# Two-layer modulated transformer with FFNs, differential attention and gated linear recurrence

A Trainium2 kernel in Tile, and a series of changes to it. Each change is traced through the code, then its result is given.

The kernel runs two layers, each an FFN, a token mixer (differential attention in layer 0, a two-direction gated recurrence in layer 1) and a second FFN, over 768 tokens of width 1024; the last FFN and layer 1's output covers 512. `Jobs` streams weights and stored head outputs through `raw` tiles in one fixed queue, and `split` on ScalarE and VectorE turns each into a high and a low F32R part, so that TensorE forms the products with them in the three passes of `PASSES`. `J.limit`, `J.load_limit` and the gates bound how far conversion and loading run ahead, while `Ticker` and `Events` interleave attention, scan or norm steps with the matmuls. Normalised activations and the first `TAIL` heads' outputs take turns in `hT` tiles, residuals stay in `x` and, across the mixers, in `x_d`, sublayer outputs gather in `y`, and head outputs pass through `on_d` in DRAM. Tile dependencies and slot releases order the engines.

## The inputs

The reference program's inputs, by name, type and shape:

~~~text
x: float32 [1, 512, 1024]
c: float32 [1, 1024]
ctx: float32 [1, 256, 1024]
c_ctx: float32 [1024]
w_mod: float32 [2, 1024, 9216]
b_mod: float32 [2, 9216]
norm_g: float32 [2, 6, 1024]
ffn_w_in: float32 [2, 2, 1024, 5632]
ffn_w_out: float32 [2, 2, 2816, 1024]
da_w_qkv: float32 [1, 1024, 3072]
da_lambda: float32 [1, 4, 64]
da_subln: float32 [1, 128]
da_w_o: float32 [1, 1024, 1024]
hg_w_in: float32 [1, 1024, 5120]
hg_lower_bound: float32 [2, 2, 1024]
hg_norm: float32 [1, 128]
hg_w_o: float32 [1, 1024, 1024]
gqa_w_qkv: float32 [0, 1024, 1536]
gqa_q_norm: float32 [0, 128]
gqa_k_norm: float32 [0, 128]
gqa_w_o: float32 [0, 1024, 1024]
~~~

## The kernel

This version passes the check below. Parts that the changes do not touch are left out, as marked.

~~~python
import bisect
import math
from contextlib import ExitStack
from functools import partial
from itertools import chain
import concourse.bass as bass
import concourse.tile as tile
from concourse import mybir
from concourse._compat import with_exitstack
F32 = mybir.dt.float32
F32R = mybir.dt.float32r
U32 = mybir.dt.uint32
AF = mybir.ActivationFunctionType
ALU = mybir.AluOpType
AX = mybir.AxisListType
PSUM = bass.MemoryType.PSUM
DRAM = bass.MemoryType.DRAM
P = 128
D = 1024
KC = D // P
NLAT = 512
NCTX = 256
NTOK = NLAT + NCTX
LT = NLAT // P
CT = NCTX // P
NT = LT + CT
DFF = 2816
FC = DFF // P
EPS = 1e-6
HEADS = 8
TAIL = 5
NPAIR = HEADS // 2
LAM_INIT = 0.8 - 0.6 * math.exp(-0.3 * 0)
GROUPS = [(0, 1), (1, 3), (4, 3), (7, 3), (10, 3), (13, 3), (16, 3), (19, 3)]
# ... lines 35 to 60 left out
):
    nc = tc.nc
    ctx.enter_context(tc.manual_schedule())
    def pool(name, bufs=1, space=None, side=None):
        kw = {}
        if space is not None:
            kw["space"] = space
        if side is not None:
            kw["side"] = side
        return tc.tile_pool(name=name, bufs=bufs, reuse_waits="tile", **kw)
    dram = ctx.enter_context(tc.tile_pool(name="dram", bufs=1, space=DRAM))
# ... lines 72 to 76 left out
    def tmp(shape, dtype=F32):
        return cur["tmp"].tile(shape, dtype, tag="tmp", name="tmp")
# ... lines 79 to 81 left out
    def ps_mm(shape):
        return mmp.tile(shape, F32, tag="mm", name="mm")
    def ps_tp(shape):
        return tpp.tile(shape, F32, tag="tp", name="tp")
    def ps_gv(shape):
        return gvp.tile(shape, F32, tag="gv", name="gv")
    x_d = dram.tile([NT, P, D], F32, name="x_d")
    gg_d = [dram.tile([2, D], F32, name=f"gg_d{i}") for i in range(6)]
    on_d = [[dram.tile([P, NTOK], F32, name=f"on_d{l}_{h}") for h in range(HEADS)] for l in range(2)]
    st_d = {
        (p, w): dram.tile([4, 2, 2, 32, NTOK], F32, name=f"st_d{p}{w}") for p in range(NPAIR) for w in "qk"
    }
    ident = per.tile([P, P], F32, name="ident")
    ones = per.tile([P, 1], F32, name="ones")
    epsc = per.tile([P, 1], F32, name="epsc")
    halfc = per.tile([P, 1], F32, name="halfc")
    cs = per.tile([P, KC, 2], F32, name="cs")
    pick = per.tile([P, 2, 32], F32, name="pick")
    bm = per.tile([P, 2, 9, KC], F32, name="bm")
    ng = per.tile([P, 2, 6, KC], F32, name="ng")
    modF = per.tile([P, 2, 9, KC, 2], F32, name="modF")
    Af = per.tile([P, 6, KC, 2], F32, name="Af")
    GGf = per.tile([P, 6, 2, KC], F32, name="GGf")
    craw = sm.tile([P, KC, 2], F32, name="craw", bufs=1)
# ... lines 106 to 113 left out
    class Jobs:
        def __init__(self):
# ... lines 116 to 125 left out
            self.units = []
        def add(self, key, src, shape, use, gate=None, unit=False):
            self.pos[key] = len(self.jobs)
            if gate is not None:
                self.gates[len(self.jobs)] = gate
            if unit:
                self.units.append(len(self.jobs))
            self.jobs.append((key, src, shape, use))
        def load_to(self, n):
            while self.loaded < min(n, len(self.jobs), self.load_limit):
                key, src, shape, _ = self.jobs[self.loaded]
                r = rawp.tile(shape, F32, tag="raw", name="raw")
                nc.sync.dma_start(out=r, in_=src)
                self.raws[self.loaded] = r
                self.loaded += 1
        def upto(self, n):
            n = min(n, self.limit, len(self.jobs))
            while self.done < n and self.gates.get(self.done, True) in self.open:
                self.load_to(self.done + 1)
                key, _, _, use = self.jobs[self.done]
                self.res[key] = use(self.raws.pop(self.done))
                self.done += 1
                self.load_to(self.done + 3)
        def look(self, key, ahead):
            j = bisect.bisect_right(self.units, self.pos[key]) + ahead - 1
            self.upto(self.units[min(j, len(self.units) - 1)] + 1)
        def need(self, key, ahead=0):
            self.upto(self.pos[key] + 1)
            if ahead:
                self.look(key, ahead)
            return self.res.pop(key)
    J = Jobs()
    def split(dst_hi, dst_lo, src):
        nc.scalar.copy(out=dst_hi, in_=src)
        nc.vector.tensor_tensor(out=dst_lo, in0=src, in1=dst_hi.bitcast(F32), op=ALU.subtract)
    def conv_unit(raw):
        n = raw.shape
        hl = hlp.tile([P, 2] + list(n[1:]), F32R, tag="hl", name="hl")
        split(hl[:, 0], hl[:, 1], raw)
        return hl
    def conv_wo(raw):
        hl = cur["wo"].tile([P, 2, D], F32R, tag="wo", name="wo")
        split(hl[:, 0], hl[:, 1], raw)
        return hl
    def conv_on(l, h):
        def use(raw):
            n = NTOK if l == 0 else NLAT
            o = cur["oT"][:, h] if h < TAIL else cur["fp"].tile([P, 2, NTOK], F32R, tag="a", name="oa", bufs=3)
            split(o[:, 0, :n], o[:, 1, :n], raw)
            return o
        return use
    class Mods:
        def __init__(self):
            self.steps = iter(())
            self.left = 0
            self.loaded = []
            self.queue = []
            self.now = 0
            self.credit = 0.0
            self.busy = False
            self.g = None
# ... lines 187 to 201 left out
        def load(self):
            if self.todo:
# ... lines 204 to 206 left out
                r = pl.tile([P, D], F32, tag=tag, name="mw", bufs={"mr": 2, "a": 3, "wo": 3}[tag])
# ... lines 208 to 231 left out
        def chunks(self):
            for (l, part) in self.parts:
                nm = 1 if l == 1 and part >= 5 else 2
                for h in range(2):
                    while self.busy:
                        yield False
                    acc = cur["fp"].tile([P, 2, 512], F32, tag="acc", name="acc", bufs=1)
# ... lines 239 to 256 left out
        def after(self, n, fn):
            self.queue.append((self.now + n, fn))
# ... lines 259 to 278 left out
        def evac(self, g):
            self.ge = tmp([P, 256])
            nc.vector.tensor_copy(self.ge, g[:, 0:256])
# ... lines 282 to 305 left out
        def gains(self, g, si):
            nc.tensor.transpose(g[0:16, 0:128], GGf[:, si].rearrange("p m c -> p (m c)"), ident)
            gt = sm.tile([16, P], F32, tag="gt", name="gt", bufs=1)
            nc.vector.tensor_copy(gt, g[0:16, 0:128])
            nc.gpsimd.dma_start(out=gg_d[si].rearrange("m (c p) -> (m c) p", p=P), in_=gt)
            self.g = None
        def pace(self, slots):
            self.credit = min(self.credit + self.left / max(slots, 1), 2.5)
            self.burst = 1
            while self.credit >= 1.0 and next(self.steps, False):
                self.credit -= 1.0
                self.burst += 1
        def due(self):
            self.now += 1
            ready = [f for n, f in self.queue if n <= self.now]
            self.queue = [e for e in self.queue if e[0] > self.now]
            for f in ready:
                f()
    M = Mods()
    def load_gg(si):
        g = []
        for m in range(2):
            g.append(cur["mr"].tile([P, D], F32, tag="mr", name="gg"))
            nc.gpsimd.dma_start(out=g[m], in_=gg_d[si][m:m + 1, :].to_broadcast([P, D]))
        return g
    def rstd_of(src, halves=False):
        junk = tmp([P, D])
        ms = sm.tile([P, 1], F32, tag="ms", name="ms")
        parts = [slice(0, 512), slice(512, D)] if halves else [slice(0, D)]
        for i, sl in enumerate(parts):
            acc = ms if i == 0 else sm.tile([P, 1], F32, tag="ms2", name="ms2", bufs=2)
# ... lines 337 to 339 left out
        r = sm.tile([P, 1], F32, tag="rs", name="rs")
# ... lines 341 to 343 left out
    class Ticker:
        def __init__(self):
            self.gen = None
            self.acc = 0.0
            self.every = 1.0
            self.now = 0.0
            self.due = []
        def later(self, delay, fn):
            self.due.append((self.now + delay, fn))
            self.due.sort(key=lambda e: e[0])
        def __call__(self, cost):
            self.now += cost
            while self.due and self.due[0][0] <= self.now:
                self.due.pop(0)[1]()
            self.acc += cost
            while self.acc >= self.every:
                self.acc -= self.every
                if self.gen is not None and next(self.gen, self) is self:
                    self.gen = None
        def finish(self):
            while self.due:
                self.due.pop(0)[1]()
            if self.gen is not None:
                for _ in self.gen:
                    pass
            self.gen = None
    class Events:
        def __init__(self, events, scale=1):
            self.events = sorted(((i * scale, f) for i, f in events), key=lambda e: e[0])
            self.n = 0
        def __call__(self, cost=None):
            self.n += 1
            while self.events and (cost is None or self.events[0][0] <= self.n):
                self.events.pop(0)[1]()
    class Boundary:
        def __init__(self, si, y, xt, gg, nxt, nt, last=False, spill=False):
            self.si, self.y, self.xt, self.gg, self.nxt, self.nt = si, y, xt, gg, nxt, nt
            self.last, self.spill = last, spill
            self.r = {}
# ... lines 383 to 387 left out
            self.look = {}
        def stage_a(self, t):
            y = self.y
            self.r[t] = rstd_of(y[:, t], self.last and t == self.nt - 1)
            self.yg[t] = tmp([P, D])
            nc.vector.tensor_tensor(out=self.yg[t], in0=y[:, t], in1=self.gg[0 if t < LT else 1], op=ALU.mult)
        def stage_b(self, t):
            yg, xt = self.yg[t], self.xt
            halves = self.last and t == self.nt - 1
            for sl in [slice(0, 512), slice(512, D)] if halves else [slice(0, D)]:
                nc.vector.scalar_tensor_tensor(
                    out=xt[:, t, sl], in0=yg[:, sl], scalar=self.r[t], in1=xt[:, t, sl], op0=ALU.mult, op1=ALU.add)
                if self.last:
                    nc.sync.dma_start(out=out[t * P:(t + 1) * P, sl], in_=xt[:, t, sl])
        def stage_n(self, t):
            self.r2[t] = rstd_of(self.xt[:, t])
            if self.spill:
                nc.scalar.dma_start(out=x_d[t], in_=self.xt[:, t])
        def stage_c(self, t):
            nc.scalar.activation(out=self.y[:, t], in_=self.xt[:, t], func=AF.Copy, scale=self.r2[t])
        def tail(self, emit_tile, extra={}):
            n = self.nt
            A, Bs, N, C = self.stage_a, self.stage_b, self.stage_n, self.stage_c
            for t in range(n):
                end = t == n - 1
                ev = list(extra.get(t, ()))
                if t >= 1:
                    ev.append((3, lambda t=t: A(t - 1)))
                if t >= 2:
                    ev.append((1, lambda t=t: Bs(t - 2)))
                if t >= 2 and not self.last:
                    ev.append((7, lambda t=t: N(t - 2)))
                if t >= 3 and not self.last and not (end and n == NT):
                    ev.append((2, lambda t=t: C(t - 3)))
                if end and n == LT and not self.last:
                    ev.append((8, lambda: Bs(n - 2)))
                if end and n == NT:
                    ev += [(0, lambda: self.advance(1)), (5, lambda: self.advance(2))]
                emit_tile(t, Events(ev, 2 if end and self.last else 1), end and self.last)
            if self.last:
                Bs(n - 2)
                A(n - 1)
                Bs(n - 1)
            elif n == NT:
                self.advance(3)
                Bs(4)
                C(2)
                C(3)
                A(5)
                self.rest = {1: [(N, 4), (Bs, 5)], 2: [(C, 4)], 3: [(N, 5)], 4: [(C, 5)]}
            else:
                C(1)
                N(2)
                self.advance(1)
                A(3)
                self.advance(2)
                C(2)
                self.rest = {-1: [(Bs, 3)], 0: [(N, 3)], 1: [(C, 3)]}
        def advance(self, n):
            if self.hT is None:
                self.hT = new_hT()
# ... lines 449 to 470 left out
        def stream(self, mm):
            self.advance(2)
            self.flush(-1)
            for j in range(2 * self.nt):
                self.advance(j + self.look.get(j, 3))
                mm(j // 4, (2 * (j % 4), 2 * (j % 4) + 1))
                self.flush(j)
        def flush(self, j):
            for f, t in self.rest.get(j, ()):
                f(t)
    def new_hT():
        return per.tile([P, KC, 2, NTOK], F32R, tag="hT", name="hT")
    PASSES = ((0, 0), (0, 1), (1, 0))
    def mm_k(ps_ap, w, mv, k, nk=KC):
        for i, (a, b) in enumerate(PASSES):
            nc.tensor.matmul(
                out=ps_ap, lhsT=w[a], rhs=mv[b],
                start=(k == 0 and i == 0), stop=(k == nk - 1 and i == 2))
    def proj_banks(blocks, tick=None):
        for k in range(KC):
            for i, (u, v) in enumerate(PASSES):
                for w, ps, hT, a, b in blocks:
                    nc.tensor.matmul(out=ps, lhsT=w[:, u, k], rhs=hT[:, k, v, a:b],
                                     start=(k == 0 and i == 0), stop=(k == KC - 1 and i == 2))
            if tick:
                tick(3 * sum(e[4] - e[3] for e in blocks) / 2400.0)
    def proj(w, hT, pt, a, b, tick=None):
        for k in range(KC):
            mm_k(pt, (w[:, 0, k], w[:, 1, k]), (hT[:, k, 0, a:b], hT[:, k, 1, a:b]), k)
            if tick:
                tick(3 * (b - a) / 2400.0)
    limits = {}
    def unit_src(ap, k=KC):
        return ap.rearrange("p (k f) -> p k f", k=k)
    def add_ffn(l, i):
        for c in range(FC):
            for gu in range(2):
                J.add(("w", l, i, c, gu), unit_src(w_in[l, i, c, gu]), [P, KC, P], conv_unit, unit=True)
            J.add(("wo", l, i, c), w_out[l, i, c * P:(c + 1) * P, :], [P, D], conv_wo,
                  gate=(l, i, [c0 for c0, n in GROUPS if c0 <= c < c0 + n][0]))
        limits["ffn", l, i] = len(J.jobs) + 3
    add_ffn(0, 0)
    for p in range(NPAIR):
# ... lines 514 to 518 left out
    def add_o(l, tag, wsrc):
        n = NTOK if l == 0 else NLAT
        def on(h):
            J.add((tag + "on", h), on_d[l][h][:, :n], [P, n], conv_on(l, h))
        def wo(h):
            J.add((tag + "wo", h), wsrc[h * P:(h + 1) * P, :], [P, D], conv_unit if h < TAIL else conv_wo, unit=h < TAIL)
        for h in range(TAIL):
            on(h)
            wo(h)
        limits[tag + "o"] = len(J.jobs)
        for h in range(TAIL, HEADS):
            wo(h)
        for h in range(TAIL, HEADS):
            on(h)
    limits["da"] = len(J.jobs)
    add_o(0, "d", da_wo)
    limits["dao2"] = len(J.jobs) + 3
    add_ffn(0, 1)
    add_ffn(1, 0)
    for h in range(HEADS):
        if h % 2 == 0:
            for kh in range(2):
                J.add(("hi", h // 2, kh), unit_src(hg_i[h // 2, kh], 4), [P, 4, 256], conv_unit, unit=True)
        for kd in range(4):
            J.add(("hw", h, kd), unit_src(hg_w[h, kd]), [P, KC, P], conv_unit, unit=True)
    limits["hg"] = len(J.jobs)
    add_o(1, "h", hg_wo)
    limits["hgo2"] = len(J.jobs) + 3
    add_ffn(1, 1)
    def out_tile(t, aT, wos, y, firstg, tick=None, small=False):
        n = len(aT)
        po = None if small else ps_mm([P, D])
        for half in ((0,), (1,)) if small else ((0, 1),):
            if small:
                po = ps_tp([P, 512])
            for ci in range(n):
                for pi, (u, v) in enumerate(PASSES):
                    for hh in half:
                        nc.tensor.matmul(
                            out=po if small else po[:, hh * 512:(hh + 1) * 512],
                            lhsT=aT[ci][:, u, t * P:(t + 1) * P],
                            rhs=wos[ci][:, v, hh * 512:(hh + 1) * 512],
                            start=(ci == 0 and pi == 0), stop=(ci == n - 1 and pi == 2))
                    if tick:
                        tick(0.214 * len(half))
            if isinstance(tick, Events) and half[-1] == 1:
                tick()
            sl = slice(half[0] * 512, (half[-1] + 1) * 512)
            dst = y[:, t, sl]
            src = po if small else po[:, sl]
            if firstg and small:
                nc.scalar.copy(out=dst, in_=src)
            elif firstg:
                nc.vector.tensor_copy(dst, src)
            else:
                nc.vector.tensor_tensor(out=dst, in0=dst, in1=src, op=ALU.add)
    def ffn(l, i, fp, xt, B0, nt, nxt, mods, last=False, spill=False):
        si = 3 * l + 2 * i
        width = nt * P
        y = None
        gg = None
# ... lines 580 to 582 left out
        def halves(ap):
            return ap.rearrange("p (b c) -> p b c", b=2)[:, :, 0:NTOK // 2]
        def chunk(w, ps):
            if nt == LT:
                proj(w, hT, ps, 0, NLAT)
            else:
                proj_banks([(w, ps[:, b], hT, 384 * b, 384 * b + 384) for b in range(2)])
        def flat(ap, like):
            return ap[:, :width].rearrange("p (b c) -> p b c", b=2) if len(like.shape) == 3 else ap[:, :width]
        J.open.add((l, i, 0))
        for gi, (c0, gn) in enumerate(GROUPS):
            aT = []
            wos = []
            for c in range(c0, c0 + gn):
# ... lines 597 to 603 left out
                    def fetch(_):
                        ws.append(J.need(("w", l, i, c, 1)))
# ... lines 606 to 609 left out
                    def part(w, ps, b, ks):
                        sl = slice(256 * b, 256 * b + 256)
                        for k in ks:
                            mm_k(ps[:, sl], (w[:, 0, k], w[:, 1, k]), (B0.hT[:, k, 0, sl], B0.hT[:, k, 1, sl]), k)
                    late = []
                    def mm(b, ks):
                        part(wg, pg, b, ks)
                        if late:
                            part(ws[0], pu, *late.pop())
                        late.append((b, ks))
                        if b == 1 and ks[0] == 0 and mods:
                            M.start(mods, [(cur["mr"], "mr")] * 2)
                        if b == nt // 2 - 1 and ks[0] == 4:
                            J.look(("w", l, i, c, 1), 1)
# ... lines 624 to 652 left out
                a = fp.tile([P, 2, NTOK], F32R, tag="a", name="a", bufs=3)
# ... lines 654 to 662 left out
        B = Boundary(si, y, xt, gg, nxt, nt, last, spill)
        B.tail(lambda t, T, small: out_tile(t, aT, wos, y, False, T, small))
        return B
    def open_ffn(st, i):
        cur["tmp"] = st.enter_context(pool(f"tmp{i}", 4))
        cur["mr"] = st.enter_context(pool(f"mr{i}", 2))
        cur["wo"] = st.enter_context(pool(f"wo{i}", 3))
        cur["fp"] = st.enter_context(pool(f"ffn{i}"))
        return cur["fp"]
    def y_tile():
        return cur["y"].tile([P, NT, D], F32, tag="y", name="y")
    with ExitStack() as st:
# ... lines 675 to 677 left out
        xt = fp.tile([P, NT, D], F32, tag="x", name="xt")
        B0 = Boundary(None, y0, xt, None, 0, NT)
        def load_x(t):
            src = x[t * P:(t + 1) * P, :] if t < LT else xc[(t - LT) * P:(t - LT + 1) * P, :]
            nc.sync.dma_start(out=xt[:, t], in_=src)
# ... lines 683 to 688 left out
        N_, C_ = B0.stage_n, B0.stage_c
        for t in range(2):
            load_x(t)
            N_(t)
            C_(t)
        M.start([(0, 0), (0, 1)], [(cur["mr"], "mr")] * 2 + [(fp, "a")] * 3 + [(cur["wo"], "wo")] * 3, wide)
        J.limit = limits["ffn", 0, 0]
        J.load_to(2)
        for t in range(2, NT):
# ... lines 698 to 700 left out
        B = ffn(0, 0, fp, xt, B0, NT, 1, [(0, q) for q in range(2, 8)], spill=True)
        first = (ps_mm([P, D]), ps_mm([P, D]))
        wu = [J.need(("dqk", 0, 0, ab)) for ab in range(2)]
        def part(ab, b, ks):
            sl = slice(256 * b, 256 * b + 256)
            for k in ks:
                mm_k(first[ab][:, sl], (wu[ab][:, 0, k], wu[ab][:, 1, k]), (B.hT[:, k, 0, sl], B.hT[:, k, 1, sl]), k)
        late = []
        def mm_first(b, ks):
            part(0, b, ks)
            if late:
                part(1, *late.pop())
            late.append((b, ks))
        B.stream(mm_first)
        part(1, *late.pop())
        hT = B.hT
    def o_groups(tag, groups, ykey, nt, tick):
        y = cur[ykey]
        got = {}
        def fetch(h):
            got[h] = (J.need((tag + "on", h)), J.need((tag + "wo", h)))
        for h in groups[0]:
            fetch(h)
        for gi, hs in enumerate(groups):
            aT = [got[h][0] for h in hs]
            wos = [got[h][1] for h in hs]
            nxt = list(groups[gi + 1]) if gi + 1 < len(groups) else []
            room = 3 - len(hs)
            for t in range(nt):
                out_tile(t, aT, wos, y, gi == 0, tick, True)
                if nxt and room and t % 2 == 0:
                    fetch(nxt.pop(0))
                    room -= 1
                if t == nt - 1:
                    for h in nxt:
                        fetch(h)
                yield
    lamN = per.tile([P, 1], F32, name="lamN")
    sub8 = per.tile([P, 1], F32, name="sub8")
    lbv = per.tile([P, 2, HEADS], F32, name="lbv")
    oml = per.tile([P, 2, HEADS], F32, name="oml")
    hgn = per.tile([P, 1], F32, name="hgn")
    y_st = ExitStack()
    with ExitStack() as st:
        dp = st.enter_context(pool("da"))
        pst = ExitStack()
        pp = pst.enter_context(pool("dproj"))
        J.limit = limits["da"]
        J.load_limit = limits["do"]
        CSt = pp.tile([P, 2, NLAT], F32, name="CSt")
        nc.sync.dma_start(out=CSt, in_=rope_cs)
        lp = pp.tile([P, 4, 64], F32, tag="rt", name="lp", bufs=2)
        nc.sync.dma_start(out=lp, in_=da_lam.to_broadcast([P, 256]).rearrange("p (a b) -> p a b", a=4))
        nc.sync.dma_start(out=sub8, in_=da_sub)
        nc.sync.dma_start(out=hgn, in_=hg_ng)
        lb = pp.tile([P, 2, 2, HEADS], F32, tag="rt", name="lb", bufs=2)
        nc.sync.dma_start(out=lb, in_=hg_lb)
        lq = sm.tile([P, 2, 64], F32, tag="gt", name="lq", bufs=1)
        lv = lp.rearrange("p (a two) b -> p a two b", two=2)
        nc.vector.tensor_tensor(out=lq, in0=lv[:, :, 0], in1=lv[:, :, 1], op=ALU.mult)
        ls = sm.tile([P, 2], F32, tag="ls", name="ls", bufs=1)
        nc.vector.reduce_sum(out=ls, in_=lq, axis=AX.X)
        le = sm.tile([P, 2], F32, tag="le", name="le", bufs=1)
# ... lines 764 to 767 left out
        lm = sm.tile([P, 2, HEADS], F32, tag="lm", name="lm", bufs=1)
        nc.vector.tensor_tensor(out=lm, in0=lb[:, :, 0], in1=lb[:, :, 1], op=ALU.max)
        for dd in range(2):
            nc.vector.tensor_tensor(out=lb[:, :, dd], in0=lb[:, :, dd], in1=lm, op=ALU.subtract)
        nc.scalar.activation(out=lb, in_=lb, func=AF.Exp)
        nc.vector.tensor_tensor(out=lm, in0=lb[:, :, 0], in1=lb[:, :, 1], op=ALU.add)
        nc.vector.reciprocal(out=lm, in_=lm)
        for dd in range(2):
            nc.vector.tensor_tensor(out=lb[:, :, dd], in0=lb[:, :, dd], in1=lm, op=ALU.mult)
        nc.vector.tensor_tensor(out=lbv, in0=lb[:, :, 0], in1=lb[:, :, 1], op=ALU.add)
        nc.vector.tensor_tensor(out=lbv, in0=lbv, in1=lb[:, :, 0], op=ALU.subtract)
        nc.vector.tensor_scalar(out=oml, in0=lbv, scalar1=-1.0, scalar2=1.0, op0=ALU.mult, op1=ALU.add)
        stk = {}
        def load_stack(p, hh):
            st_ = dp.tile([P, 5, NTOK], F32R, tag="stk", name="stk", bufs=2)
            q, k = st_d[p, "q"], st_d[p, "k"]
            def ld(half, c, src):
                nc.sync.dma_start(out=st_[64 * half:64 * half + 64, c].bitcast(F32),
                                  in_=src.rearrange("a i t -> (a i) t"))
# ... lines 787 to 797 left out
        def work():
            if fin and next(fin[0], 1) == 1:
                fin.pop(0)
        def drain():
            J.load_limit = 1 << 30
            J.load_to(J.done + 3)
            while fin:
                work()
                yield
                yield
        def attn(p, vh):
# ... lines 809 to 812 left out
            def scores_softmax(hh, t, between):
                n = NTOK if t < LT else NCTX
                st_ = stk[p, hh]
                if t == 0:
                    s0s[hh] = sm.tile([P, NT], F32, tag="s0", name="s0", bufs=3)
                s1 = sm.tile([P, 1], F32, tag="s1", name="s1")
# ... lines 819 to 830 left out
                for m in range(2):
                    nm = sm.tile([P, 1], F32, tag="nm", name="nm")
# ... lines 833 to 836 left out
                for m in range(2):
                    pt = dp.tile([P, NTOK], F32, tag=f"p{m}", name="pt", bufs=2 - m)
# ... lines 839 to 843 left out
            def combine(hh, t):
                pts, s1, n = state[hh, t]
                rc = sm.tile([P, 1], F32, tag="rc", name="rc")
                nc.vector.reciprocal(out=rc, in_=s1)
                c1 = sm.tile([P, 1], F32, tag="c1", name="c1")
                nc.vector.scalar_tensor_tensor(out=c1, in0=rc, scalar=s0s[hh][:, t:t + 1], in1=lamN, op0=ALU.mult, op1=ALU.mult)
                nc.vector.scalar_tensor_tensor(
                    out=pts[0][:, :n], in0=pts[1][:, :n], scalar=c1, in1=pts[0][:, :n], op0=ALU.mult, op1=ALU.add)
            def transp(hh, t):
                pts, _, n = state.pop((hh, t))
                nk = n // P
                if t % 2 == 0:
                    aTs[hh, t // 2] = dp.tile([P, NT, 2, 256], F32R, tag="aT", name="aT", bufs=2)
# ... lines 857 to 867 left out
                def lo():
                    for o, i0, i1 in parts:
                        nc.vector.tensor_tensor(out=o, in0=i0, in1=i1, op=ALU.subtract)
                return lo
            ofs = {}
            def av(hh, b):
# ... lines 874 to 881 left out
                if b == 0:
                    ofs[hh] = dp.tile([P, NTOK], F32, tag="of", name="of", bufs=2)
                nc.scalar.copy(out=ofs[hh][:, b * 256:b * 256 + 256], in_=ot)
            def finish(hh):
                of = ofs.pop(hh)
                s0 = s0s.pop(hh)
                r = sm.tile([P, NT], F32, tag="r2", name="r2", bufs=2)
                e = sm.tile([P, NT], F32, tag="e2", name="e2", bufs=2)
                nc.vector.scalar_tensor_tensor(out=e, in0=s0, scalar=EPS, in1=s0, op0=ALU.mult, op1=ALU.mult)
                sq = dp.tile([P, NTOK], F32, tag="sq", name="sq", bufs=1)
# ... lines 892 to 912 left out
                def between():
                    return transp(h1, t1) if idx else (lambda: None)
# ... lines 915 to 933 left out
        def need_spread(key, ahead):
            u = J.need(key)
            for i in range(ahead):
                if T.gen is None:
                    T.later(1.0 + 3.0 * i, lambda i=i: J.look(key, i + 1))
                else:
                    splits.append(lambda i=i: J.look(key, i + 1))
            return u
# ... lines 942 to 945 left out
        T = Ticker()
        for p in range(NPAIR):
            T.every = 45.5 / 42
            for wi, w in enumerate("qk"):
                ab_t = None
                qs = 0.125 if w == "q" else 1.0
                for ab in range(2):
                    if p == 0 and wi == 0:
                        if ab_t is None:
                            ab_t = pp.tile([P, 2, NTOK], F32, tag="ab", name="ab_t")
# ... lines 956 to 958 left out
                    for (a0, a1) in ((0, NLAT), (NLAT, NTOK)):
                        pl = ps_tp([P, 512])
                        proj(u, hT, pl[:, 0:a1 - a0], a0, a1, T)
                        if ab_t is None:
                            ab_t = pp.tile([P, 2, NTOK], F32, tag="ab", name="ab_t")
                        nc.scalar.activation(out=ab_t[:, ab, a0:a1], in_=pl[:, 0:a1 - a0], func=AF.Copy, scale=qs)
                hl = pp.tile([P, 2, 2, NTOK], F32R, tag="qkhl", name="qkhl")
                def rotated(ab, t1, hl=hl):
                    split(hl[:, 0, ab, 0:NLAT], hl[:, 1, ab, 0:NLAT], t1)
                def stored(ab_t=ab_t, hl=hl, w=w, p=p):
                    split(hl[:, 0, :, NLAT:], hl[:, 1, :, NLAT:], ab_t[:, :, NLAT:])
                    for j in range(4):
                        nc.sync.dma_start(out=st_d[p, w][j].rearrange("v a i t -> i (v a) t"),
                                          in_=hl[32 * j:32 * j + 32].rearrange("p v a t -> p (v a) t").bitcast(F32))
                    if w == "k":
                        load_stack(p, 0)
                def rotate(ab, ab_t=ab_t):
                    t1 = pp.tile([P, NLAT], F32, tag="rt", name="t1", bufs=2)
                    t2 = pp.tile([P, NLAT], F32, tag="rt", name="t2", bufs=2)
                    nc.gpsimd.tensor_tensor(out=t1, in0=ab_t[:, 0, 0:NLAT], in1=CSt[:, ab], op=ALU.mult)
                    nc.gpsimd.tensor_tensor(out=t2, in0=ab_t[:, 1, 0:NLAT], in1=CSt[:, 1 - ab], op=ALU.mult)
                    nc.gpsimd.tensor_tensor(out=t1, in0=t1, in1=t2, op=ALU.subtract if ab == 0 else ALU.add)
                    return t1
                def first_half(t1, hl=hl, rotate=rotate, rotated=rotated):
                    rotated(0, t1, hl)
                    t1 = rotate(1)
                    def second_half(hl=hl, rotated=rotated, stored=stored):
                        rotated(1, t1, hl)
                        stored()
                    T.later(2.5, second_half)
                t1 = rotate(0)
                T.later(2.4, lambda t1=t1, f=first_half: f(t1))
            vh = [dp.tile([P, NT, 2, P], F32R, tag="vh", name="vh", bufs=3) for _ in range(2)]
            wv = [J.need(("dv", p, 0)), need_spread(("dv", p, 1), 1)]
            for t2_ in range(NT // 2):
                pv = ps_tp([P, 2, 256])
                for tt in range(2):
                    t = 2 * t2_ + tt
                    for k in range(KC):
                        wk = wv[k // 4][:, :, k % 4]
                        for i_, (a, b) in enumerate(PASSES):
                            nc.tensor.matmul(out=pv[:, tt], lhsT=hT[:, k, a, t * P:(t + 1) * P], rhs=wk[:, b],
                                             start=(k == 0 and i_ == 0), stop=(k == KC - 1 and i_ == 2))
                        T(0.32)
                for hh in range(2):
# ... lines 1004 to 1009 left out
        pst.close()
        cur["y"] = y_st.enter_context(pool("y1", 1, side="right"))
        y = y_tile()
        cur["yo"] = y
        cur["oT"] = new_hT()
        J.limit = limits["do"]
        T.every = 41.0 / 56
        outs = o_groups("d", [(0,), (1, 2), (3, 4)], "yo", NT, T)
        while T.gen is not None and next(outs, outs) is not outs:
            pass
        T.finish()
    def mixer_tail(l, tag, si, nt, nxt, fp, xp, outs):
        J.load_limit = 1 << 30
        J.limit = limits[("da", "hg")[l] + "o2"]
        wos = []
        for h in range(TAIL, HEADS):
            wos.append(J.need((tag + "wo", h)))
            next(outs, None)
        for _ in outs:
            pass
        aT = [J.need((tag + "on", h)) for h in range(TAIL, HEADS)]
        gg = load_gg(si)
        for t in range(nt):
            nc.sync.dma_start(out=xp[:, t], in_=x_d[t])
        B = Boundary(si, cur["yo"], xp, gg, nxt, nt)
        first = J.pos["w", l, 1, 0, 0]
        extra = {1: [(5, lambda: J.upto(first + 1))], 2: [(5, lambda: J.upto(first + 2))]}
        B.tail(lambda t, T, small: out_tile(t, aT, wos, cur["yo"], False, T, small), extra)
        return B
    with ExitStack() as st:
        fp = open_ffn(st, 1)
        xp = fp.tile([P, NT, D], F32, tag="x", name="xp")
        B = mixer_tail(0, "d", 1, NT, 2, fp, xp, outs)
        J.limit = limits["ffn", 0, 1]
        B = ffn(0, 1, fp, xp, B, NT, 3, [(0, 8)] + [(1, q) for q in range(0, 3)])
        J.limit = limits["ffn", 1, 0]
        B = ffn(1, 0, fp, xp, B, NT, 4, [(1, q) for q in range(3, 9)], spill=True)
        vfirst = (ps_mm([P, 4, 256]), ps_mm([P, 4, 256]))
        wv = [J.need(("hi", 0, 0)), J.need(("hi", 0, 1))]
        def part(j, b, ks):
            t = 2 * b + j
            for k in ks:
                mm_k(vfirst[j][:, b], (B.hT[:, k, 0, t * P:(t + 1) * P], B.hT[:, k, 1, t * P:(t + 1) * P]),
                     (wv[k // 4][:, 0, k % 4], wv[k // 4][:, 1, k % 4]), k)
# ... lines 1054 to 1058 left out
    with ExitStack() as st:
        hp = st.enter_context(pool("hg"))
        J.limit = limits["hg"]
        J.load_limit = limits["ho"]
        mk = hp.tile([P, 7, P], U32, name="mk")
        nc.sync.dma_start(out=mk, in_=lmask)
        def blk(ap, L):
            return ap.rearrange("p (n two l) -> p n two l", two=2, l=L)
        def scan(h, F, Kt, qv, gs, v2):
            hh = h % 2
            Qt = hp.tile([P, 2, NLAT], F32, tag="Qt", name="Qt", bufs=1)
            kd = hp.tile([P, NLAT], F32, tag="kd", name="kd", bufs=1)
            for d in range(2):
                nc.vector.tensor_tensor(out=Qt[:, d], in0=qv, in1=F[:, d, 0:NLAT], op=ALU.mult)
            nc.vector.tensor_tensor(out=kd, in0=Kt[:, 0, 0:NLAT], in1=Kt[:, 1, 0:NLAT], op=ALU.add)
            diag = hp.tile([P, LT, P], F32, tag="att", name="att", bufs=1)
            packs = {}
            def pack(lev):
                L = 1 << (lev - 1)
                Kp = hp.tile([P, NLAT], F32, tag="Kp", name="Kp", bufs=2)
                Qp = hp.tile([P, NLAT], F32, tag="Qp", name="Qp", bufs=2)
                for d in range(2):
                    nc.scalar.copy(out=blk(Kp, L)[:, :, d], in_=blk(Kt[:, d, 0:NLAT], L)[:, :, d])
                    nc.scalar.copy(out=blk(Qp, L)[:, :, 1 - d], in_=blk(Qt[:, d], L)[:, :, 1 - d])
                packs[lev] = (Kp, Qp)
            Ts = [F]
            def muls(lev):
                L = 1 << (lev - 1)
                T = Ts[-1]
# ... lines 1088 to 1098 left out
                Tn = hp.tile([P, 2, nk], F32, tag=f"T{lev % 2}", name="Tn", bufs=1)
# ... lines 1100 to 1122 left out
            kt_ = hp.tile([P, 10, P], F32, tag="kt_", name="kt_", bufs=1)
            S = hp.tile([P, 2, LT, P], F32, tag="S", name="S", bufs=1)
# ... lines 1125 to 1156 left out
            for t in (0, 3, 1, 2):
                sl = slice(t * P, (t + 1) * P)
                nc.tensor.matmul(out=ot[:, sl], lhsT=v2[:, t, hh * P:(hh + 1) * P], rhs=diag[:, t], start=True, stop=False)
                nc.tensor.matmul(out=ot[:, sl], lhsT=S[:, 0, t], rhs=Qt[:, 0, sl], start=False, stop=False)
                nc.tensor.matmul(out=ot[:, sl], lhsT=S[:, 1, LT - 1 - t], rhs=Qt[:, 1, sl], start=False, stop=True)
            of = hp.tile([P, NLAT], F32, tag="of", name="of", bufs=1)
            nc.scalar.copy(out=of, in_=ot)
            sq = hp.tile([P, NLAT], F32, tag="sq", name="sq", bufs=1)
            nc.scalar.activation(out=sq, in_=of, func=AF.Square)
            yield
            if h == HEADS - 1:
                J.load_limit = 1 << 30
                J.load_to(J.done + 3)
# ... lines 1170 to 1172 left out
            r = sm.tile([P, LT], F32, tag="r4", name="r4")
# ... lines 1174 to 1182 left out
            nc.vector.tensor_tensor(out=of, in0=of, in1=gs, op=ALU.mult)
            nc.gpsimd.dma_start(out=on_d[1][h][:, 0:NLAT], in_=of)
            yield
        T = Ticker()
        v2 = None
        for h in range(HEADS):
            T.every = (29.0 + (15 if h % 2 == 0 else 0)) / 17
            if h % 2 == 0:
                v2n = hp.tile([P, NT, 256], F32, tag="v2", name="v2", bufs=2)
                if h == 0:
                    for j in range(2):
                        nc.scalar.copy(out=v2n.rearrange("p (b j) n -> p j b n", j=2)[:, j], in_=vfirst[j][:, 0:3])
                else:
                    wv = [J.need(("hi", h // 2, 0), 1), J.need(("hi", h // 2, 1), 1)]
                    for t2_ in range(NT // 2):
                        pv = ps_tp([P, 2, 256])
                        for tt in range(2):
                            t = 2 * t2_ + tt
                            for k in range(KC):
                                wk = wv[k // 4][:, :, k % 4]
                                for i_, (a, b) in enumerate(PASSES):
                                    nc.tensor.matmul(out=pv[:, tt], lhsT=hT[:, k, a, t * P:(t + 1) * P], rhs=wk[:, b],
                                                     start=(k == 0 and i_ == 0), stop=(k == KC - 1 and i_ == 2))
                                T(0.32)
                        nc.scalar.copy(out=v2n[:, 2 * t2_:2 * t2_ + 2], in_=pv)
            F = hp.tile([P, 2, NTOK], F32, tag="F", name="F", bufs=2)
            Kt = hp.tile([P, 2, NTOK], F32, tag="Kt", name="Kt", bufs=2)
            qv = hp.tile([P, NLAT], F32, tag="qv", name="qv", bufs=2)
            gs = hp.tile([P, NLAT], F32, tag="gs", name="gs", bufs=2)
            for kd_ in range(4):
                u = J.need(("hw", h, kd_), 2)
                pl = ps_tp([P, 512])
                if kd_ < 2:
                    pc = ps_tp([P, 512])
                    proj_banks(((u, pl[:, 0:384], hT, 0, 384), (u, pc[:, 0:384], hT, 384, NTOK)), T)
                    nc.scalar.activation(out=F[:, kd_, 0:384], in_=pl[:, 0:384], func=AF.Sigmoid)
                    nc.scalar.activation(out=F[:, kd_, 384:], in_=pc[:, 0:384], func=AF.Sigmoid)
                    nc.vector.tensor_scalar(out=F[:, kd_], in0=F[:, kd_], scalar1=oml[:, kd_, h:h + 1],
                                            scalar2=lbv[:, kd_, h:h + 1], op0=ALU.mult, op1=ALU.add)
                    nc.vector.tensor_scalar(out=Kt[:, kd_], in0=F[:, kd_], scalar1=-1.0, scalar2=1.0,
                                            op0=ALU.mult, op1=ALU.add)
                else:
                    proj(u, hT, pl, 0, NLAT, T)
                    dst = qv if kd_ == 2 else gs
                    nc.scalar.activation(out=dst, in_=pl, func=AF.Sigmoid)
                    nc.vector.tensor_tensor(out=dst, in0=dst, in1=pl, op=ALU.mult)
# ... lines 1229 to 1231 left out
            T.gen = scan(h, F, Kt, qv, gs, v2)
        cur["y"] = y_st.enter_context(pool("y2", 1, side="right"))
        cur["yo"] = y_tile()
        cur["oT"] = new_hT()
        J.limit = limits["ho"]
        T.every = 0.8
        outs = o_groups("h", [(0,), (1, 2), (3, 4)], "yo", LT, T)
        while T.gen is not None and next(outs, outs) is not outs:
            pass
        T.finish()
    with ExitStack() as st:
        fp = open_ffn(st, 2)
        xp = fp.tile([P, NT, D], F32, tag="x", name="xp")
        B = mixer_tail(1, "h", 4, LT, 5, fp, xp, outs)
        J.limit = limits["ffn", 1, 1]
        ffn(1, 1, fp, xp, B, LT, None, [], last=True)
    y_st.close()
def _layout(inputs):
# ... lines 1250 to 1277 left out
    col = np.tile(np.arange(64, dtype=np.float32), NLAT // 64)
    ang = np.concatenate([r[:, None] * inv, col[:, None] * inv], axis=-1).astype(np.float32)
    co = np.tile(np.cos(ang.astype(np.float64)).astype(np.float32).T, (4, 1))
    si = np.tile(np.sin(ang.astype(np.float64)).astype(np.float32).T, (4, 1))
# ... lines 1282 to 1289 left out
_INS = ["x", "xc", "cT", "w_mod", "bmT", "ngT", "w_in", "w_out", "da_qk", "da_v", "da_lam", "da_sub", "da_wo",
        "hg_w", "hg_i", "hg_lb", "hg_ng", "hg_wo", "rope_cs", "eye", "lmask"]
def kernel(**inputs):
# ... lines 1293 to 1300 left out
    for name in _INS:
        arr = lay[name]
        arrays[f"in_{name}_dram"] = arr
        args.append(nc.dram_tensor(f"in_{name}_dram", arr.shape, _mybir.dt.from_np(arr.dtype), kind="ExternalInput").ap())
    o = nc.dram_tensor("out_0_dram", (NLAT, D), _mybir.dt.from_np(_np.dtype("float32")), kind="ExternalOutput").ap()
# ... lines 1306 to 1310 left out
~~~

## The check

Each version is built for the chip and then run in the instruction-level simulator with its race detector on. The run must end, and the outputs must be finite and agree with the reference within bounds. A version can fail by a data race (a PSUM bank conflict among them), a semaphore race, a deadlock, NaN or inf, wrong values, a read of memory that it has not written, or a refusal by the build. The simulator fills memory that was never written with NaN and refuses most reads of bytes that still belong to an earlier tile. Tile gives a tile its slot at its first write; tiles of one tag take their slots in the order in which the code first writes them, while other ready work may be reordered; a deadlock over slots is found when the kernel is built.

## Change 1, to the kernel above

~~~diff
--- before.py
+++ after.py
@@ -405,6 +405,27 @@
                 nc.scalar.dma_start(out=x_d[t], in_=self.xt[:, t])
         def stage_c(self, t):
             nc.scalar.activation(out=self.y[:, t], in_=self.xt[:, t], func=AF.Copy, scale=self.r2[t])
+        def tail_short(self, emit_tile, more, extra):
+            A, Bs, N, C, adv = self.stage_a, self.stage_b, self.stage_n, self.stage_c, self.advance
+            emit_tile(0, Events(()), False)
+            emit_tile(1, Events(extra[1] + [(3, lambda: A(0))]), False)
+            A(1)
+            Bs(0)
+            more()
+            N(0)
+            Bs(1)
+            more()
+            C(0)
+            N(1)
+            emit_tile(2, Events(extra[2] + [(3, lambda: C(1)), (9, lambda: adv(1))]), False)
+            emit_tile(3, Events([(1, lambda: adv(2)), (3, lambda: A(2)), (4, lambda: adv(3)), (7, lambda: adv(4)),
+                                 (8, lambda: Bs(2))]), False)
+            A(3)
+            N(2)
+            Bs(3)
+            C(2)
+            N(3)
+            C(3)
         def tail(self, emit_tile, extra={}):
             n = self.nt
             A, Bs, N, C = self.stage_a, self.stage_b, self.stage_n, self.stage_c
@@ -522,14 +543,21 @@
             J.add((tag + "on", h), on_d[l][h][:, :n], [P, n], conv_on(l, h))
         def wo(h):
             J.add((tag + "wo", h), wsrc[h * P:(h + 1) * P, :], [P, D], conv_unit if h < TAIL else conv_wo, unit=h < TAIL)
-        for h in range(TAIL):
+        if l == 0:
+            for h in range(TAIL):
+                on(h)
+                wo(h)
+            limits[tag + "o"] = len(J.jobs)
+            for h in range(TAIL, HEADS):
+                wo(h)
+            for h in range(TAIL, HEADS):
+                on(h)
+            return
+        for h in range(HEADS):
+            wo(h)
             on(h)
-            wo(h)
-        limits[tag + "o"] = len(J.jobs)
-        for h in range(TAIL, HEADS):
-            wo(h)
-        for h in range(TAIL, HEADS):
-            on(h)
+            if h == TAIL - 1:
+                limits[tag + "o"] = len(J.jobs)
     limits["da"] = len(J.jobs)
     add_o(0, "d", da_wo)
     limits["dao2"] = len(J.jobs) + 3
@@ -539,7 +567,7 @@
         if h % 2 == 0:
             for kh in range(2):
                 J.add(("hi", h // 2, kh), unit_src(hg_i[h // 2, kh], 4), [P, 4, 256], conv_unit, unit=True)
-        for kd in range(4):
+        for kd in (0, 2, 1, 3):
             J.add(("hw", h, kd), unit_src(hg_w[h, kd]), [P, KC, P], conv_unit, unit=True)
     limits["hg"] = len(J.jobs)
     add_o(1, "h", hg_wo)
@@ -719,6 +747,7 @@
         got = {}
         def fetch(h):
             got[h] = (J.need((tag + "on", h)), J.need((tag + "wo", h)))
+        cur["left"] = len(groups) * nt
         for h in groups[0]:
             fetch(h)
         for gi, hs in enumerate(groups):
@@ -734,6 +763,7 @@
                 if t == nt - 1:
                     for h in nxt:
                         fetch(h)
+                cur["left"] -= 1
                 yield
     lamN = per.tile([P, 1], F32, name="lamN")
     sub8 = per.tile([P, 1], F32, name="sub8")
@@ -1022,17 +1052,31 @@
         J.load_limit = 1 << 30
         J.limit = limits[("da", "hg")[l] + "o2"]
         wos = []
-        for h in range(TAIL, HEADS):
-            wos.append(J.need((tag + "wo", h)))
-            next(outs, None)
-        for _ in outs:
-            pass
-        aT = [J.need((tag + "on", h)) for h in range(TAIL, HEADS)]
+        aT = []
+        if l == 0:
+            for h in range(TAIL, HEADS):
+                wos.append(J.need((tag + "wo", h)))
+                next(outs, None)
+            for _ in outs:
+                pass
+            aT = [J.need((tag + "on", h)) for h in range(TAIL, HEADS)]
+        else:
+            for h in range(TAIL, HEADS):
+                while h == HEADS - 1 and cur["left"] > 2:
+                    next(outs)
+                wos.append(J.need((tag + "wo", h)))
+                if cur["left"] > 2:
+                    next(outs)
+                aT.append(J.need((tag + "on", h)))
         gg = load_gg(si)
         for t in range(nt):
             nc.sync.dma_start(out=xp[:, t], in_=x_d[t])
         B = Boundary(si, cur["yo"], xp, gg, nxt, nt)
         first = J.pos["w", l, 1, 0, 0]
+        if l == 1:
+            B.tail_short(lambda t, T, small: out_tile(t, aT, wos, cur["yo"], False, T, small), lambda: next(outs, None),
+                         {1: [(6, lambda: J.upto(first + 1))], 2: [(5, lambda: J.upto(first + 2))]})
+            return B
         extra = {1: [(5, lambda: J.upto(first + 1))], 2: [(5, lambda: J.upto(first + 2))]}
         B.tail(lambda t, T, small: out_tile(t, aT, wos, cur["yo"], False, T, small), extra)
         return B
@@ -1186,7 +1230,9 @@
         T = Ticker()
         v2 = None
         for h in range(HEADS):
-            T.every = (29.0 + (15 if h % 2 == 0 else 0)) / 17
+            T.every = (26.0 + (15 if h % 2 == 0 else 0)) / 17
+            if h == HEADS - 1:
+                J.limit += 1
             if h % 2 == 0:
                 v2n = hp.tile([P, NT, 256], F32, tag="v2", name="v2", bufs=2)
                 if h == 0:
@@ -1209,7 +1255,7 @@
             Kt = hp.tile([P, 2, NTOK], F32, tag="Kt", name="Kt", bufs=2)
             qv = hp.tile([P, NLAT], F32, tag="qv", name="qv", bufs=2)
             gs = hp.tile([P, NLAT], F32, tag="gs", name="gs", bufs=2)
-            for kd_ in range(4):
+            for kd_ in (0, 2, 1, 3):
                 u = J.need(("hw", h, kd_), 2)
                 pl = ps_tp([P, 512])
                 if kd_ < 2:
~~~

The change gives layer 1 a `tail_short` interleaved with the last `o_groups` steps, reorders its `on`/`wo` and `hw` jobs, shortens `T.every` and raises `J.limit` at the last head. Two things are to be checked: whether the `hl` slots cover the last group's `wos` plus units converted before both `more()` calls, and whether the job admitted by `J.limit += 1` writes only a live tile.

`mixer_tail` calls `next(outs)` until at most two steps are left, so group `(1, 2)` is finished. The remaining steps read two `hl` tiles, `("hwo", 3)` and `("hwo", 4)`; heads 5 to 7 use `conv_wo` and the `wo` pool. Only tile 1's `J.upto(first + 1)` converts a unit before the `more()` calls, and `J.upto(first + 2)` stands in tile 2, after both. That makes three `hl` tiles, as many as `o_groups` already holds in the kernel above, where `room = 3 - len(hs)` lets it fetch head 3 after tile 0 of group `(1, 2)`, while the later tiles still read heads 1 and 2. The second `more()` also ends the reads of `cur["oT"]`, ahead of `adv(1)`, which asks for the next `hT`.

Layer 1 now queues `wo(h)` before `on(h)`, so the job at `limits["hg"]` is `("hwo", 0)`. Its `conv_unit` allocates its own `hl` tile and leaves `cur["oT"]` alone. Queue and loop both run 0, 2, 1, 3, so at head 7 with `kd_` 1 the unread units are 1, 3 and `("hwo", 0)`: three again. `("hon", 0)` stays behind the limit until `J.limit = limits["ho"]`, which follows `cur["oT"] = new_hT()`, so it writes a live tile.

Verdict: it passes the check.

Result: the version passed the check.

## Change 2, on top of change 1

~~~diff
--- before.py
+++ after.py
@@ -407,7 +407,7 @@
             nc.scalar.activation(out=self.y[:, t], in_=self.xt[:, t], func=AF.Copy, scale=self.r2[t])
         def tail_short(self, emit_tile, more, extra):
             A, Bs, N, C, adv = self.stage_a, self.stage_b, self.stage_n, self.stage_c, self.advance
-            emit_tile(0, Events(()), False)
+            emit_tile(0, Events(extra[0]), False)
             emit_tile(1, Events(extra[1] + [(3, lambda: A(0))]), False)
             A(1)
             Bs(0)
@@ -417,7 +417,7 @@
             more()
             C(0)
             N(1)
-            emit_tile(2, Events(extra[2] + [(3, lambda: C(1)), (9, lambda: adv(1))]), False)
+            emit_tile(2, Events([(3, lambda: C(1)), (9, lambda: adv(1))]), False)
             emit_tile(3, Events([(1, lambda: adv(2)), (3, lambda: A(2)), (4, lambda: adv(3)), (7, lambda: adv(4)),
                                  (8, lambda: Bs(2))]), False)
             A(3)
@@ -1075,7 +1075,7 @@
         first = J.pos["w", l, 1, 0, 0]
         if l == 1:
             B.tail_short(lambda t, T, small: out_tile(t, aT, wos, cur["yo"], False, T, small), lambda: next(outs, None),
-                         {1: [(6, lambda: J.upto(first + 1))], 2: [(5, lambda: J.upto(first + 2))]})
+                         {0: [(5, lambda: J.upto(first + 1))], 1: [(7, lambda: J.upto(first + 2))]})
             return B
         extra = {1: [(5, lambda: J.upto(first + 1))], 2: [(5, lambda: J.upto(first + 2))]}
         B.tail(lambda t, T, small: out_tile(t, aT, wos, cur["yo"], False, T, small), extra)
~~~

The change moves the `J.upto(first + 1)` and `J.upto(first + 2)` events of `tail_short` from tiles 1 and 2 to tiles 0 and 1. Two things are to be checked: whether `raw` slots and loads are available for these conversions at their new places, and whether each `hl` tile they write can get a slot while the `more()` calls still have `wos` to read.

`load_limit` is `1 << 30` in `mixer_tail`, and the conversion of `("hon", 7)` ends in `self.load_to(self.done + 3)`. The raws of both units are therefore requested before tile 0, from `w_in`, which nothing stores to. This place holds.

The two steps that `cur["left"] > 2` leaves to `more()` still read the `hl` tiles of `("hwo", 3)` and `("hwo", 4)`. In the block of `open_ffn(st, 1)`, `hT`, `x`, `y`, tmp, `mr`, `wo`, `a` and `acc` take 48+24+24+16+8+24+18+4 = 166 of 208 KiB. The three 4 KiB raws that `self.load_to(self.done + 3)` asks for leave 30, room for three 8 KiB `hl` tiles. Tile 0's event takes the third. Tile 1's `J.upto(first + 2)` needs a fourth, so its `nc.scalar.copy` waits, and the subtract of `split` waits on VectorE, whose queue the Trainium skill's PSUM page calls strict FIFO.

The two `more()` steps ask for four `ps_tp` banks, and their `nc.vector.tensor_tensor` evacuations stand behind that subtract. Two `mm` tiles take four of eight banks and `gv` one, leaving three. The fourth `tp` tile gets no slot, so the last matmuls on heads 3 and 4 never run, neither `hl` tile is released, and the copy never starts.

Verdict: it deadlocks.

Result: the version deadlocked.

~~~text
DeadlockException: Deadlock detected!
Tile hl_21755 (needed by I-21756, InstTensorCopy from kernel.py::159) is waiting for a slot of tag 'hl' (without tag= or offset=, a tile's tag is its name) of pool 'hlp' (bufs=3); all of that tag's slots are held by hl_21502, hl_21614, hl_21718.
Tile tp_21805 (needed by I-21806, InstMatmult from kernel.py::585) is waiting for a slot of tag 'tp' (without tag= or offset=, a tile's tag is its name) of pool 'ps_tp' (bufs=3); all of that tag's slots are held by tp_21774, tp_21782, tp_21797.
Tile raw_21758 (needed by I-21759, InstDMACopy from kernel.py::138) is waiting for a slot of tag 'raw' (without tag= or offset=, a tile's tag is its name) of pool 'rawp' (bufs=3); all of that tag's slots are held by raw_21692, raw_21697, raw_21721.
[cut]
~~~

## Change 3, on top of change 1

~~~diff
--- before.py
+++ after.py
@@ -543,21 +543,14 @@
             J.add((tag + "on", h), on_d[l][h][:, :n], [P, n], conv_on(l, h))
         def wo(h):
             J.add((tag + "wo", h), wsrc[h * P:(h + 1) * P, :], [P, D], conv_unit if h < TAIL else conv_wo, unit=h < TAIL)
-        if l == 0:
-            for h in range(TAIL):
-                on(h)
-                wo(h)
-            limits[tag + "o"] = len(J.jobs)
-            for h in range(TAIL, HEADS):
-                wo(h)
-            for h in range(TAIL, HEADS):
-                on(h)
-            return
-        for h in range(HEADS):
+        for h in range(TAIL):
+            on(h)
             wo(h)
+        limits[tag + "o"] = len(J.jobs)
+        for h in range(TAIL, HEADS):
+            wo(h)
+        for h in range(TAIL, HEADS):
             on(h)
-            if h == TAIL - 1:
-                limits[tag + "o"] = len(J.jobs)
     limits["da"] = len(J.jobs)
     add_o(0, "d", da_wo)
     limits["dao2"] = len(J.jobs) + 3
~~~

The change restores one job order in `add_o` for both layers, with `on` before `wo` for the first `TAIL` heads and the remaining `wo` before the remaining `on`. Two things are to be checked: whether the job that `J.limit += 1` admits at the last head writes into a live tile, and whether the layer 1 loop in `mixer_tail` finds slots for the jobs each `J.need` converts.

`add_o(1, "h", hg_wo)` now queues `on(0)` first, so the job at `limits["hg"]` is `("hon", 0)`. At head 7 `J.limit += 1` admits it: `J.need(("hw", h, kd_), 2)` with `kd_` 1 looks past unit 3 to `("hwo", 0)`, and `upto` stops after `("hon", 0)`. Its `conv_on` splits into `cur["oT"][:, h]`. The second `cur["oT"] = new_hT()` follows the head loop, so this is layer 0's tile.

An `hT` tile takes 48 KiB. Two of them with `x`, `y`, tmp, `mr`, `wo` and `a` (114 KiB) make 210, over the 208 KiB on the Trainium skill's SBUF page, so the tag has one slot. Layer 0's tile keeps it at least until the write at head 7. That write needs `on_d[1][0]`, stored by `scan` from projections of a later `hT`. The later tiles queue behind the `hT` of `ffn(0, 1, ...)`, whose first write waits for the slot. The circle is closed.

In `mixer_tail`, `J.need((tag + "on", h))` at head 5 also converts `wo` 6 and 7: three `wo` tiles in three slots, and three `a` tiles with `bufs=3`. That place has room, but `hT` stops the build earlier.

Verdict: it deadlocks.

Result: the version deadlocked.

~~~text
DeadlockException: Deadlock detected!
Tile mw_9461 (needed by I-9462, InstDMACopy from kernel.py::212) is waiting for a slot of tag 'mr' of pool 'mr1' (bufs=2); all of that tag's slots are held by gg_9099, mw_9459.
Tile hT_9275 (needed by I-9284, InstTensorCopy from kernel.py::489) is waiting for a slot of tag 'hT' (without tag= or offset=, a tile's tag is its name) of pool 'per' (bufs=1); all of that tag's slots are held by hT_8192.
If the tiles on a line above must be live at the same time, raise bufs= for their tag or give some of them another tag.
  line 1345, in kernel: with _tile.TileContext(nc) as tc:
~~~
